# A change to a kernel

A Trainium2 kernel in raw Bass. Each change is traced through the code before it is run; then its result is given, and at the end why.

## The inputs

From the reference program:

~~~python
D_MODEL = 1024
BATCH = 1
SEQ = 256
DEPTH = 2
N_MIXERS = 2
N_REC_LAYERS = (DEPTH + 1) // 2
N_ATT_LAYERS = DEPTH // 2
EPS = 1e-6
D_RNN = D_MODEL
RG_BLOCKS = 4
RG_BW = D_RNN // RG_BLOCKS
CONV_W = 4
RG_C = 8.0
H_ATT = 16
D_QK = 64
D_V = 64
D_LAT = 128
H_IDX = 8
D_IDX = 64
TOPK_MAX = 256
Q_BLOCK = 128
ATT_SCALE = D_QK ** -0.5
IDX_W_SCALE = (H_IDX ** -0.5) * (D_IDX ** -0.5)
ATT_IN_SPLITS = [H_ATT * D_QK,
                 H_ATT * D_QK + D_LAT,
                 H_ATT * D_QK + D_LAT + H_IDX * D_IDX,
                 H_ATT * D_QK + D_LAT + H_IDX * D_IDX + D_IDX]
ATT_IN_DIM = ATT_IN_SPLITS[-1] + H_IDX
NUM_BUCKETS = 32
MAX_DISTANCE = 128
MAX_EXACT = NUM_BUCKETS // 2
D_FF = 4 * D_MODEL
DEPTH_2 = 1
GRID_W = 64
CTX_LEN = 256
D_BRANCH = D_MODEL // 2
NA_HEAD_DIM = 64
NA_HEADS = D_BRANCH // NA_HEAD_DIM
WIN_ROWS = 8
WIN_COLS = 16
Q_COLS = 16
BAND_COLS = min(Q_COLS + WIN_COLS, GRID_W)
SHORT_CONV_W = 3
CONF_CONV_W = 31
N_BRANCH = 3
NEG_INF = -1e30
def setup_inputs(seed=0):
    out = dict(first_inputs(seed))
    for name, value in second_inputs(seed + 1).items():
        if name != "x":
            out[name + "_2"] = value
    return out
def setup_inputs(seed=0):
    import zlib
    import numpy as np
    out = dict(_drawn_inputs(seed))
    spreads = {}
    factors = {'rec_b_a': 8.0,
     'rec_b_x': 8.0,
     'att_kv_norm_g': 7.488,
     'ctx_2': 2.742,
     'q_norm_g_2': 8.0,
     'k_norm_g_2': 8.0,
     'rpb_2': 52.912,
     'conv_conf_b_2': 8.0,
     'ln_conf_g_2': 5.851,
     'ln_conf_b_2': 25.811}
    for name, (base, spread) in spreads.items():
        noise = np.random.default_rng([zlib.crc32(name.encode()), seed]).standard_normal(out[name].shape)
        drawn = base * np.exp(spread * noise) if base else spread * noise
        out[name] = __import__('jax').numpy.asarray(drawn.astype(out[name].dtype))
    for name, factor in factors.items():
        out[name] = (out[name] * factor).astype(out[name].dtype)
    return out
~~~

## The kernel

This version passes the check below. Parts that the changes do not touch are left out, as marked.

~~~python
from contextlib import ExitStack
import numpy as np
import concourse.bass as bass
from concourse import mybir
F32 = mybir.dt.float32
F32R = mybir.dt.float32r
ACT = mybir.ActivationFunctionType
ALU = mybir.AluOpType
P = 128
S = 256
D = 1024
DT = D // P
FF = 4 * D
FT = FF // P
EPS = 1e-6
QB = S // P
CONV_W = 4
RG_C = 8.0
H1, DH = 16, 64
LAT = 128
H_IDX, D_IDX = 8, 64
TOPK = 64
NB = 32
RLEN = S + P
IDX_SCALE = (H_IDX ** -0.5) * (D_IDX ** -0.5)
ATT_SCALE = DH ** -0.5
DB = 512
BT = DB // P
H2 = 8
GRID_W, ROWS, WIN_COLS = 64, S // 64, 16
RPB_R, RPB_C = 15, 31
CC_W = 31
SC_W = 3
MASKED = -1e30
TAKEN = -3e38
# ... lines 36 to 42 left out
U0 = {}
_u = 0
for _n, _c in STAGES:
    U0[_n] = _u
# ... lines 47 to 53 stand in the diff
_u = 0
for _n, _c in FILLS:
    F0[_n] = _u
# ... lines 57 to 78 left out
    def link(self, ins):
        self(ins)
        self.wait()
def quads(eng, u0, u1, body):
# ... lines 83 to 86 left out
    full = (u1 - u) // 4
    if full >= 2:
        with eng.Fori(u // 4, u // 4 + full) as q:
            for r in range(4):
                body(q, r)
        u += 4 * full
# ... lines 93 to 99 stand in the diff
            return scope.enter_context(nc.sbuf_tensor(name, shape, dt))
        def sem(name):
            return ctx.enter_context(nc.semaphore(name))
# ... lines 103 to 106 left out
        xh = sb("xh", [P, 12, S], F32R)
        xl = sb("xl", [P, 12, S], F32R)
# ... lines 109 to 115 stand in the diff
        rctx = sb("rctx", [P, S])
        sqt = sb("sqt", [P, 2, S])
# ... lines 118 to 126 left out
        hcl = sb("hcl", [P, DT, S], F32R)
        with ExitStack() as room5:
# ... lines 129 to 141 stand in the diff
            pT2 = sb("pT2", [P, 2, 512], F32, room5)
            nm2 = sb("nm2", [P, 2], F32, room5)
            den2 = sb("den2", [P, 2], F32, room5)
            rden2 = sb("rden2", [P, 2], F32, room5)
# ... lines 146 to 151 left out
            ca = sb("ca", [P, BT, S], F32, room5)
# ... lines 153 to 157 left out
        qsq = (cu, cz, bz)
        with ExitStack() as room:
            xr = sb("xr", [P, DT, S + CONV_W - 1], F32, room)
# ... lines 161 to 163 left out
            gate = sb("gate", [P, DT, S], F32, room)
# ... lines 165 to 171 left out
            relt = sb("relt", [H1, RLEN], F32, room)
# ... lines 173 to 178 left out
        with ExitStack() as room:
            ci = sb("ci", [P, 6, S], F32, room)
            qT = sb("qT", [P, DT, S], F32, room)
            kT = sb("kT", [P, DT, S], F32, room)
            V = sb("V", [P, QB, D], F32, room)
# ... lines 184 to 186 left out
            cn = sb("cn", [P, S], F32, room)
            cnh = sb("cnh", [P, S], F32R, room)
            cnl = sb("cnl", [P, S], F32R, room)
# ... lines 190 to 193 left out
            rtok = sb("rtok", [P, QB], F32, room)
            caus = sb("caus", [P, P + S], F32, room)
            amask = sb("amask", [P, P + S], F32, room)
            rl = sb("rl", [P, 2, 512], F32, room)
# ... lines 198 to 205 stand in the diff
            rden = sb("rden", [P, 2, 4], F32, room)
        bank = [ctx.enter_context(nc.psum_tensor(f"bank{i}", [P, 512], F32)) for i in range(8)]
        LOGIT = (bank[4], bank[5])
        TURN = bank[6]
        OUTB = bank[7]
# ... lines 211 to 222 stand in the diff
        S_ = {n: sem(n) for n in names}
        s_raw = [sem(f"raw_loaded{i}") for i in range(4)]
        s_adaw = [sem(f"ada_loaded{i}") for i in range(2)]
        s_bl = [sem(f"bias_loaded{i}") for i in range(2)]
        def col(name, i=0, n=1):
            return cols[:, C0[name] + i:C0[name] + i + n]
        def wide(ap, n=2):
            return ap.unsqueeze(1).to_broadcast([P, n, S])
        def two(b):
            return b[:, :].rearrange("p (a n) -> p a n", a=2)
# ... lines 233 to 235 left out
        GROUPS = [(0, 4 * i, 4, e, P) for i in range(2) for e in range(2)] + \
                 [(1, 2 * i, 2, e, S) for i in range(4) for e in range(2)]
        NG = len(GROUPS)
        NG2 = 2 * H2
# ... lines 240 to 255 left out
        def _(pool):
# ... lines 257 to 290 left out
            def squares_by_tile(k, f0, before=None, after=None):
                zero_acc(k)
                for m in range(DT):
                    if before:
                        before(m)
                    pool.wait_ge(S_["bank_emptied"], f0 + m + 1)
                    add_squares(x[:, m], sqt[:, 0], acc[:, m % 2], m == DT - 1)
                    if after:
# ... lines 299 to 305 stand in the diff
                                ALU.mult).then_inc(S_["ixc_ready"], 1)
            squares_by_pair(x, 1, lambda j: pool.wait_ge(S_["bank_emptied"], F0["rec_out"] + j + 1),
                            after=lambda j: load_ada(2 + j))
            def mlp_squares(name):
                u0, f0 = U0["up" + name], F0["up" + name]
                def square(q, r):
                    pool.wait_ge(S_["bank_emptied"], q * 4 + (r + 1 - u0 + f0))
                    G.tensor_tensor(sqb[:, r % 2], tq[:, r % 2], tq[:, r % 2], ALU.mult).then_inc(S_["h_square"], 1)
# ... lines 314 to 317 left out
            pool.wait_ge(S_["chunk_used"], 2 * U0["up0"])
            pool.dma_start(cx[:], ctx_in).then_inc(S_["ctx_loaded"], 16)
            squares_by_tile(2, F0["down0"], after=lambda m: [load_ada(i) for i in (2 * m + 10, 2 * m + 11) if i < ADA_M])
# ... lines 321 to 331 stand in the diff
                if m == 0:
                    pool.wait_ge(S_["rstd_ready"], 4)
                G.tensor_tensor(cx[:, m], cx[:, m], rctx[:], ALU.mult).then_inc(S_["ctx_scaled"], 1)
# ... lines 335 to 352 stand in the diff
            G.memset(cvp[:, :, S + 1:S + 2], 0.0).then_inc(S_["borders5_ready"], 1)
            G.memset(up[:, :, 0:CC_W // 2], 0.0).then_inc(S_["borders5_ready"], 1)
            G.memset(up[:, :, S + CC_W // 2:], 0.0).then_inc(S_["borders5_ready"], 1)
            squares_by_pair(x, 6, lambda j: pool.wait_ge(S_["x1_ready"], 2 * j + 2))
# ... lines 357 to 364 stand in the diff
            G.tensor_tensor(bb[:], bb[:], bc[:], ALU.mult).then_inc(S_["yb_ready"], 1)
            pool.wait_ge(S_["outs2_copied"], NG2)
            G.tensor_tensor(oT[:], oT[:], za[:], ALU.mult).then_inc(S_["ya_ready"], 1)
            pool.wait_ge(S_["conf_centred"], 1)
            G.tensor_tensor(ca[:], cu[:], cu[:], ALU.mult).then_inc(S_["conf_squared"], 1)
        @block.tensor
        def _(pe):
            mmul = nc.tensor.matmul
            def acc3(dst, slot, off, rh, rlo, start, stop):
                hi, lo = whi[:, slot, off:off + P], wlo[:, slot, off:off + P]
# ... lines 375 to 379 left out
            def emptied(n, s="bank_emptied"):
                if not (isinstance(n, int) and n < 2):
                    pe.wait_ge(S_[s], n - 1)
# ... lines 383 to 398 left out
            def stage(name, rhs, skip=0, n=None, **kw):
                n = NUNITS[name] - skip if n is None else n
                gemm(U0[name] + skip, n, F0[name] + skip, rhs, **kw)
# ... lines 402 to 477 left out
            mmul(TURN[:, 0:S], ones[:], csq[:], start=True, stop=True).then_inc(S_["c_sum"], 1)
            def dots(g):
                b, j, lo = g // 4, g % 4 // 2, 64 * (g % 2)
                nk = P if b == 0 else S
                if g >= 2:
                    pe.wait_ge(S_["dots_relu"], g - 1)
                for i in range(2):
# ... lines 485 to 528 stand in the diff
                if g:
                    pe.wait_ge(S_[copied], g)
                for i in range(4):
                    mm = nc.tensor.transpose(TURN[:, i * P:(i + 1) * P], src[:, g % depth, i * P:(i + 1) * P], ident)
                mm.then_inc(S_[done], 1)
            def outs(g):
                b, t0, nh, e, nk = GROUPS[g]
                pe.wait_ge(S_["turned_copied"], g + 1)
                if g:
                    pe.wait_ge(S_["outs_lo"], g)
                for i in range(nh):
                    for kb in range(nk // P):
                        mm = mmul(OUTB[:, i * P:(i + 1) * P], V[:, kb, (t0 + i) * P:(t0 + i + 1) * P],
                                  pT[:, g % 2, i * nk + kb * P:i * nk + (kb + 1) * P],
# ... lines 543 to 558 stand in the diff
            stage("ck", hcs, n=1, first_wait=lambda k: pe.wait_ge(S_["ctx_lo"], k + 1))
            square_sum(5)
            stage("ck", hcs, skip=1)
            def values(name, rh, rlo, unit):
                u, f0 = U0[name] + unit, F0[name]
                if unit == 0:
                    pe.wait_ge(S_["bank_emptied"], f0)
                for c in range(2):
                    chunk_ready(0, 0, 2 * u + c)
                    sl = (2 * u + c) % 4
                    for i in range(2):
                        k = 4 * unit + 2 * c + i
                        wh, wl = whi[:, sl, i * 512:(i + 1) * 512], wlo[:, sl, i * 512:(i + 1) * 512]
                        for b in range(QB):
# ... lines 573 to 576 left out
                            mm = mmul(dst, rlo[:, k, tok], wh, start=False, stop=k == DT - 1)
                    mm.then_inc(S_["chunk_used"], 1)
# ... lines 579 to 581 left out
            stage("k", xs, first_wait=lambda k: pe.wait_ge(S_["h5_lo"], k + 1))
# ... lines 583 to 602 stand in the diff
                if g == 0:
# ... lines 604 to 612 stand in the diff
                if g:
                    pe.wait_ge(S_["outs2_copied"], g)
                for kb in range(4):
                    mm = mmul(OUTB[:, 0:P], vv[:, kb, (h // 2) * P:(h // 2 + 1) * P], pT2[:, g % 2, kb * P:(kb + 1) * P],
                              start=kb == 0, stop=kb == 3)
                mm.then_inc(S_["outs2_full"], 1)
# ... lines 619 to 650 left out
            for i, name in enumerate(("out_a", "out_b", "out_c")):
                pe.wait_ge(S_["ys_lo"], i + 1)
                for j in range(4):
                    emptied(F0[name] + j)
                    C = 2 * U0[name] + j
# ... lines 656 to 670 left out
        def _(act):
# ... lines 672 to 685 left out
            def ahead(u):
                next_split(u // 4, u % 4)
# ... lines 688 to 792 left out
            for g in range(8):
# ... lines 794 to 799 left out
                A(rl[:, g % 2, 0:2 * n], LOGIT[g % 2][:, 0:2 * n], ACT.Relu).then_inc(S_["dots_relu"], 1)
                if g == 0:
                    act.wait_ge(S_["c_normed"], 1)
# ... lines 803 to 817 stand in the diff
                act.wait_ge(S_["probs_turned"], g + 1)
# ... lines 819 to 832 stand in the diff
            for j in range(4):
                ahead(U0["att_out"] + j)
                act.wait_ge(S_["bank_emptied"], F0["att_out"] + j + 1)
# ... lines 836 to 843 left out
            for t in range(DT):
                act.wait_ge(S_["h5_ready"], t + 1)
                A(xh[:, t], x5(t), ACT.Copy).then_inc(S_["h5_hi"], 1)
            ahead(U0["cv"] + 1)
# ... lines 848 to 856 stand in the diff
                    act.wait_ge(S_["probs2_turned"], g - 2)
                if g >= 2:
                    act.wait_ge(S_["probs2_ready"], g - 1)
                A(pt2[:, g % 3], lt2[:, g % 2], ACT.Exp, scale=-1.0, bias=nm2[:, g % 2:g % 2 + 1],
                  accum_out=den2[:, g % 2:g % 2 + 1]).then_inc(S_["exp2_ready"], 1)
            def copy_turned2(g):
                act.wait_ge(S_["probs2_turned"], g + 1)
# ... lines 864 to 892 left out
            for i in range(5):
# ... lines 894 to 900 stand in the diff
                empty("gates", i, gt, ACT.Sigmoid)
                if i == 7:
                    act.wait_ge(S_["conf_var"], 1)
                    A(rt[:], OUTB[:, 0:S], ACT.Sqrt, bias=eps[:], scale=1.0 / DB).then_inc(S_["conf_root"], 1)
# ... lines 905 to 909 left out
            act.wait_ge(S_["chunk_used"], 2 * U0["out_a"])
# ... lines 911 to 922 left out
        def _(dve):
# ... lines 924 to 936 left out
            def ahead(u):
                next_split(u // 4, u % 4)
# ... lines 939 to 942 left out
            def rstd(k, dst):
                dve.wait_ge(S_["root_ready"], k + 1)
                V_.reciprocal(dst, rt[:]).then_inc(S_["rstd_ready"], 1)
                dve.wait_ge(S_["rstd_ready"], k + 1)
            def full(u, c=1):
                dve.wait_ge(S_["chunk_used"], 2 * u + c + 1)
            def emptied(ins):
                ins.then_inc(S_["bank_emptied"], 1)
# ... lines 951 to 963 left out
            V_.tensor_scalar(lamt[:, 0], lamt[:, 1], -2.0 * RG_C, None, ALU.mult).then_inc(S_["lam_ready"], 1)
            V_.tensor_scalar(lamt[:, 4], lamt[:, 1], RG_C, None, ALU.mult).then_inc(S_["lam_ready"], 1)
            V_.tensor_scalar(lamt[:, 5], lamt[:, 1], -RG_C, None, ALU.mult).then_inc(S_["lam_ready"], 1)
# ... lines 967 to 1131 left out
                emptied(V_.tensor_tensor(ci[:, 2 * j:2 * j + 2], two(bank[(F0["lat"] + j) % 2]), wide(R[:, 0]), ALU.mult))
            dve.wait_ge(S_["wi_psum"], 1)
            ch.link(V_.tensor_scalar(rtok[:], OUTB[:, 16:16 + QB], IDX_SCALE, None, ALU.mult))
            for b in range(QB):
                ch(V_.tensor_scalar(wi[:, b], OUTB[:, 8 * b:8 * b + 8], rtok[:, b:b + 1], None, ALU.mult))
            ch.wait()
            dve.wait_ge(S_["c_root"], 1)
# ... lines 1139 to 1148 stand in the diff
                    h = 2 * (2 * (g % 4 // 2) + i) + g % 2
                    prev = (caus[:, 0:P] if b == 0 else caus[:, P:P + S]) if h == 0 else dst
                    ins = V_.scalar_tensor_tensor(dst, rl[:, g % 2, i * n:(i + 1) * n], wi[:, b, h:h + 1], prev,
                                                  ALU.mult, ALU.add)
                    if i:
                        ins.then_inc(S_["dots_used"], 1)
# ... lines 1155 to 1194 stand in the diff
                b, t0, nh, e, nk = GROUPS[g]
                dve.wait_ge(S_["exp_ready"], g + 1)
# ... lines 1197 to 1203 stand in the diff
                dve.wait_ge(S_["outs_hi"], g + 1)
                ps, t, tok = slice(64 * e, 64 * e + 64), slice(t0, t0 + nh), slice(b * P, (b + 1) * P)
# ... lines 1206 to 1218 stand in the diff
                x_lo(2 * j, "g_mlp1", 24 + 2 * j + 1)
                x_lo(2 * j + 1, "g_mlp1", 24 + 2 * j + 2)
            def ctx_lo(m):
                dve.wait_ge(S_["ctx_hi"], m + 1)
                V_.tensor_tensor(hcl[:, m], cx[:, m], hch[:, m].bitcast(F32), ALU.subtract).then_inc(S_["ctx_lo"], 1)
# ... lines 1224 to 1229 left out
            def copy_out(name, j, dst):
                full(U0[name] + j)
                emptied(V_.tensor_copy(dst, two(bank[(F0[name] + j) % 2])))
            copy_out("ck", 0, kk[:, 0:2, S:2 * S])
            ahead(U0["ck"] + 1)
            copy_out("ck", 1, kk[:, 2:4, S:2 * S])
            ahead(U0["cv"])
            rstd(6, R[:, 1])
# ... lines 1238 to 1244 stand in the diff
                    h5_lo(t - 1)
# ... lines 1246 to 1257 left out
            copy_values("v", 0)
# ... lines 1259 to 1283 stand in the diff
                V_.tensor_scalar(pt2[:, g % 3], pt2[:, g % 3], rden2[:, g % 2:g % 2 + 1], None, ALU.mult)\
                    .then_inc(S_["probs2_ready"], 1)
# ... lines 1286 to 1307 left out
            for name in ("cg", "za", "cz", "bb", "bc", "bv", "bz"):
                for i in range(2):
# ... lines 1310 to 1312 left out
                    if name == "bb":
                        copy_out(name, i, bb[:, t2])
                    if name == "bc":
                        copy_out(name, i, bc[:, t2])
# ... lines 1317 to 1323 stand in the diff
                    if name == "cg" and i == 1:
                        pass
# ... lines 1326 to 1333 stand in the diff
            dve.wait_ge(S_["bank_emptied"], F0["bv"] + 2)
            for k in range(SC_W):
                for t in range(BT):
# ... lines 1337 to 1340 left out
                    ins = V_.scalar_tensor_tensor(bc[:, t], cvp[:, t, k:k + S], wk, bc[:, t], ALU.mult, ALU.add)
# ... lines 1342 to 1413 left out
def bucket(dist):
    import math
    n = np.maximum(dist, 0)
    nf = np.maximum(n, 1).astype(np.float32)
    large = 16 + (np.log(nf / np.float32(16)) / np.float32(math.log(128 / 16)) * np.float32(16)).astype(np.int32)
# ... lines 1419 to 1436 stand in the diff
def lay_weights(i):
    g = {}
    w_in = i["rec_w_in"][0]
    g["xr"], gate = tiles(w_in[:, D:]), tiles(w_in[:, :D])
# ... lines 1441 to 1443 left out
    g["rec_out"] = tiles(i["rec_w_out"][0])
# ... lines 1445 to 1449 left out
    g["lat"] = tiles(np.concatenate([wa[:, qe:qie], wa[:, qie:kie], wa[:, qie:kie]], 1))
# ... lines 1451 to 1461 left out
    g["q2"], g["ca"], g["cg"], g["za"], g["cz"] = (tiles(part(n)) for n in (0, 8, 9, 3, 10))
# ... lines 1463 to 1469 left out
def lay_cols(i):
# ... lines 1471 to 1473 left out
    parts = {"g_mix0": i["norm_mix_g"][0], "g_mlp0": i["norm_mlp_g"][0], "g_mix1": i["norm_mix_g"][1],
# ... lines 1475 to 1477 left out
             "q_g": np.tile(i["q_norm_g_2"][0], 2), "k_g": np.tile(i["k_norm_g_2"][0], 2),
             "short_w": i["conv_short_w_2"][0], "conf_w": i["conv_conf_w_2"][0], "conf_b": i["conv_conf_b_2"][0],
             "ln_g": i["ln_conf_g_2"][0], "ln_b": i["ln_conf_b_2"][0]}
    return np.ascontiguousarray(np.concatenate([c(parts[n]) for n, _ in COLS], 1))
def by_feature(a):
    return np.ascontiguousarray(np.asarray(a).reshape(S, DT, P).transpose(2, 1, 0))
def kernel(**inputs):
# ... lines 1485 to 1491 stand in the diff
        "weights": lay_weights(i), "ada_w": np.ascontiguousarray(ada), "x_in": by_feature(i["x"][0]),
# ... lines 1493 to 1504 stand in the diff
    return np.ascontiguousarray(r.results[0]["out"].transpose(2, 1, 0).reshape(1, S, D))
~~~

## The check

Each version is built for the chip and then run in the instruction-level simulator with its race detector on. The run must end, and the outputs must be finite and agree with the reference within bounds. A version can fail by a data race, a semaphore race, a deadlock, NaN or inf, wrong values, a read of memory that it has not written, or a refusal by the build. The simulator fills memory that was never written with NaN and refuses most reads of bytes that still belong to an earlier tile.

## Change 1, to the kernel above

~~~diff
--- before.py
+++ after.py
@@ -47,7 +47,7 @@
     _u += _c
 UNITS = _u
 NUNITS = dict(STAGES)
-FILLS = [("xr", 4), ("gate", 4), ("rec_out", 4), ("up0", 16), ("down0", 8), ("lat", 3), ("q", 4), ("ukuv", 8),
+FILLS = [("xr", 4), ("gate", 4), ("rec_out", 4), ("up0", 16), ("down0", 8), ("lat", 3), ("q", 4),
          ("att_out", 4), ("up1", 16), ("down1", 8), ("ck", 2), ("cv", 2), ("k", 2), ("v", 2), ("q2", 2), ("ca", 2),
          ("bb", 2), ("bc", 2), ("bv", 2), ("out_a", 4), ("out_b", 4), ("out_c", 4), ("w_o2", 4)]
 F0 = {}
@@ -93,7 +93,7 @@
     while u < u1:
         body(u // 4, u % 4)
         u += 1
-def build(nc, w, ada_w, x_in, ctx_in, cond_in, cols_in, wi_in, relb_in, rpb_in, c_sq, c_caus, c_oh, c_grp, c_grpT, c_col,
+def build(nc, w, ada_w, x_in, ctx_in, cond_in, cols_in, wi_in, relb_in, rpb_in, c_sq, c_caus, c_oh, c_col,
           rel_scratch, out):
     with ExitStack() as ctx:
         def sb(name, shape, dt=F32, scope=ctx):
@@ -109,7 +109,7 @@
         cols = sb("cols", [P, NCOLS])
         ones = sb("ones", [P, P])
         sq2 = sb("sq2", [P, 2, P])
-        ident, flip = sq2[:, 0], sq2[:, 1]
+        ident, halves = sq2[:, 0], sq2[:, 1]
         eps = sb("eps", [P, 1])
         rt = sb("rt", [P, S])
         R = sb("R", [P, 2, S])
@@ -129,13 +129,10 @@
             with ExitStack() as room:
                 q2 = sb("q2", [P, BT, S], F32, room)
                 kk = sb("kk", [P, BT, 2 * S], F32, room)
-                grpT = sb("grpT", [24, 12, P], F32, room)
-                rq = sb("rq", [24, S], F32, room)
-                rqi = sb("rqi", [24, S], F32, room)
-                bl = sb("bl", [P, 2, 2, S], F32, room)
+                rq = sb("rq", [P, 2, 2, S], F32, room)
+                bl = sb("bl", [P, 2, 2, 2 * S], F32, room)
             gt = sb("gt", [P, 3 * DT, S], F32, room5)
             vv = sb("vv", [P, 4, DB], F32, room5)
-            grp = sb("grp", [P, 12, 24], F32, room5)
             colm = sb("colm", [P, S], F32, room5)
             lt2 = sb("lt2", [P, 2, 512], F32, room5)
             pt2 = sb("pt2", [P, 3, 512], F32, room5)
@@ -198,8 +195,9 @@
             score = sb("score", [P, P + S], F32, room)
             m8 = sb("m8", [P, 8], F32, room)
             relB = sb("relB", [P, H1, S], F32, room)
+            bm = sb("bm", [P, 2, 512], F32, room)
             lt = sb("lt", [P, 2, 512], F32, room)
-            pt = sb("pt", [P, 2, 512], F32, room)
+            pt = sb("pt", [P, 3, 512], F32, room)
             pT = sb("pT", [P, 2, 512], F32, room)
             nm = sb("nm", [P, 2, 4], F32, room)
             den = sb("den", [P, 2, 4], F32, room)
@@ -211,12 +209,12 @@
         names = """x_loaded cols_loaded consts_loaded rel_loaded w_hi_ready w_lo_ready chunk_used bank_emptied
             act_bank_emptied ada_used ada_summed cond_loaded cond_ready ones_ready x_hi_ready x_lo_ready
             squares_summed sum_in_psum root_ready rstd_ready dve_chain act_chain pool_chain rel_psum rel_table
-            rel_stored rel_bias_loaded gate_ready conv_ready conv_hi conv_lo rg_bank_read lam_parts lam_ready
+            rel_stored rel_bias_loaded mask_ready bias_ready bias2_ready k_full v_full kv_emptied gate_ready conv_ready conv_hi conv_lo rg_bank_read lam_parts lam_ready
             decay_ready ixc_ready one_minus_a2 rg_scale y_ready y_hi y_lo h_hi h_square h_lo wi_loaded wi_hi wi_lo
             wi_psum c_square c_sum c_root c_normed c_hi c_lo dots_full dots_relu dots_used logits_full logits_read
             exp_ready probs_ready probs_turned turned_copied outs_full outs_hi outs_lo ctx_loaded ctx_scaled
             ctx_modulated ctx_hi ctx_lo x1_ready x1_scaled h5_ready h5_hi h5_lo consts5_loaded qk_squared qk_sums
-            qk_root qk_rstd qk_spread qk_normed logits2_full logits2_read exp2_ready probs2_ready probs2_turned
+            qk_root qk_normed logits2_full logits2_read exp2_ready probs2_ready probs2_turned
             turned2_copied outs2_full outs2_copied conf_in conf_conv conf_sum conf_centred conf_squared conf_var
             conf_root conf_normed conf_act cv_ready short_conv yb_ready ya_ready yc_ready ys_hi ys_lo merged_ready
             merged_hi merged_lo out_ready out_stored borders_ready borders5_ready""".split()
@@ -299,7 +297,8 @@
                         after(m)
             squares_by_pair(x, 0, lambda j: pool.wait_ge(S_["x_loaded"], 16))
             pool.wait_ge(S_["rel_table"], 1)
-            pool.dma_start(rel_scratch, relt[:]).then_inc(S_["rel_stored"], 16)
+            pool.dma_start(rel_scratch.rearrange("p h j -> h p j"), relt[:].unsqueeze(1).to_broadcast([H1, P, RLEN]))\
+                .then_inc(S_["rel_stored"], 16)
             for n in range(4):
                 pool.wait_ge(S_["rg_bank_read"], 8 + 2 * n + 2)
                 G.tensor_tensor(iu[:, 2 * n:2 * n + 2], iu[:, 2 * n:2 * n + 2], xc[:, 2 * n:2 * n + 2],
@@ -321,11 +320,20 @@
             pool.wait_ge(S_["rel_stored"], 16)
             pool.dma_start(wiw[:], wi_in).then_inc(S_["wi_loaded"], 16)
             pool.dma_start(caus[:], c_caus).then_inc(S_["wi_loaded"], 16)
-            pool.dma_start(relB[:], bass.AP(tensor=rel_scratch.tensor, offset=0,
-                                            ap=[[1, P], [RLEN, H1], [1, S]])).then_inc(S_["rel_bias_loaded"], 16)
+            pool.dma_start(relB[:], bass.AP(tensor=rel_scratch.tensor, offset=P - 1,
+                                            ap=[[H1 * RLEN - 1, P], [RLEN, H1], [1, S]])).then_inc(S_["rel_bias_loaded"], 16)
             pool.wait_ge(S_["bank_emptied"], F0["lat"] + 1)
             G.tensor_tensor(csq[:], ci[:, 0], ci[:, 0], ALU.mult).then_inc(S_["c_square"], 1)
             squares_by_pair(cx, 3, lambda j: pool.wait_ge(S_["ctx_loaded"], 16))
+            pool.wait_ge(S_["rel_bias_loaded"], 16)
+            for g in range(NG):
+                b, t0, nh, e, nk = GROUPS[g]
+                pool.wait_ge(S_["mask_ready"], b + 1)
+                if g >= 2:
+                    pool.wait_ge(S_["logits_read"], g - 1)
+                am = amask[:, 0:P] if b == 0 else amask[:, P:P + S]
+                G.tensor_tensor(bm[:, g % 2].rearrange("p (h k) -> p h k", h=nh), relB[:, 2 * t0 + e:2 * (t0 + nh):2, S - nk:S],
+                                am.unsqueeze(1).to_broadcast([P, nh, nk]), ALU.add).then_inc(S_["bias_ready"], 1)
             squares_by_pair(x, 4, lambda j: pool.wait_ge(S_["bank_emptied"], F0["att_out"] + j + 1))
             mlp_squares("1")
             def scale_ctx(m):
@@ -335,18 +343,21 @@
             squares_by_tile(5, F0["down1"], scale_ctx)
             pool.wait_ge(S_["ctx_modulated"], DT)
             pool.wait_ge(S_["ctx_lo"], DT)
-            for dst, src in ((grp[:], c_grp), (grpT[:], c_grpT), (colm[:], c_col)):
-                pool.dma_start(dst, src).then_inc(S_["consts5_loaded"], 16)
+            pool.dma_start(colm[:], c_col).then_inc(S_["consts5_loaded"], 16)
             def load_bias(h):
                 if h >= 2:
-                    pool.wait_ge(S_["logits2_full"], 2 * (h - 1))
+                    pool.wait_ge(S_["logits2_read"], 2 * (h - 1))
                 for qr in range(ROWS):
-                    p0 = 64 * (1 - qr % 2)
+                    p0 = GRID_W * (qr % 2)
                     pool.dma_start(
-                        bl[p0:p0 + 64, h % 2, qr // 2].rearrange("p (r c) -> p r c", c=GRID_W),
-                        bass.AP(tensor=rpb_in.tensor,
-                                offset=h * RPB_R * RPB_C + (7 - qr) * RPB_C + WIN_COLS - 1 - (GRID_W - 1),
-                                ap=[[1, GRID_W], [RPB_C, ROWS], [1, GRID_W]])).then_inc(s_bl[h % 2], 16)
+                        bl[p0:p0 + GRID_W, h % 2, qr // 2, 0:S].rearrange("p (r c) -> p r c", c=GRID_W),
+                        bass.AP(tensor=rpb_in.tensor, offset=(h * RPB_R + 7 - qr) * RPB_C + WIN_COLS - 1,
+                                ap=[[H2 * RPB_R * RPB_C - 1, GRID_W], [RPB_C, ROWS], [1, GRID_W]])).then_inc(s_bl[h % 2], 16)
+            def mask_bias(h):
+                pool.wait_ge(s_bl[h % 2], 64 * (h // 2 + 1))
+                G.tensor_tensor(bl[:, h % 2, :, 0:S], bl[:, h % 2, :, 0:S], wide(colm[:]), ALU.add)\
+                    .then_inc(S_["bias2_ready"], 1)
+            G.memset(bl[:, :, :, S:2 * S], 0.0).then_inc(S_["borders5_ready"], 1)
             load_bias(0)
             load_bias(1)
             G.memset(cvp[:, :, 0:1], 0.0).then_inc(S_["borders5_ready"], 1)
@@ -357,8 +368,12 @@
             for i, (src, name) in enumerate(((kk[:, :, S:2 * S], "ck"), (kk[:, :, 0:S], "k"), (q2[:], "q2"))):
                 pool.wait_ge(S_["bank_emptied"], F0[name] + 2)
                 G.tensor_tensor(qsq[i][:], src, src, ALU.mult).then_inc(S_["qk_squared"], 1)
+            pool.wait_ge(S_["consts5_loaded"], 16)
+            mask_bias(0)
+            mask_bias(1)
             for h in range(2, H2):
                 load_bias(h)
+                mask_bias(h)
             pool.wait_ge(S_["act_bank_emptied"], G0["bz"] + 2)
             ch.link(G.tensor_tensor(bb[:], bb[:], bz[:], ALU.mult))
             pool.wait_ge(S_["short_conv"], BT)
@@ -485,44 +500,45 @@
                     mm = mmul(LOGIT[g % 2][:, i * nk:(i + 1) * nk], ci[lo:lo + 64, 1 + 2 * j + i, b * P:(b + 1) * P],
                               ci[lo:lo + 64, 5, 0:nk], start=True, stop=True)
                 mm.then_inc(S_["dots_full"], 1)
+            pe.wait_ge(S_["bank_emptied"], F0["lat"] + 3)
             for j in range(4):
-                stage("q", xs, skip=j, n=1)
-                if j == 0:
-                    pe.wait_ge(S_["bank_emptied"], F0["lat"] + 3)
                 dots(2 * j)
                 dots(2 * j + 1)
+                stage("q", xs, skip=j, n=1)
             pe.wait_ge(S_["c_root"], 1)
             square_sum(3)
-            u, f0 = U0["ukuv"], F0["ukuv"]
+            u = U0["ukuv"]
             pe.wait_ge(S_["c_lo"], 1)
-            pe.wait_ge(S_["bank_emptied"], f0)
+            pe.wait_ge(S_["bank_emptied"], F0["q"] + 4)
             chunk_ready(0, 0, 2 * u)
             for j in range(DT):
                 mm = acc3(bank[j // 2][:, (j % 2) * S:(j % 2 + 1) * S], (2 * u) % 4, j * P, cnh[:], cnl[:], True, True)
+                if j in (1, 3, 5):
+                    mm.then_inc(S_["k_full"], 1)
             mm.then_inc(S_["chunk_used"], 1)
             chunk_ready(0, 0, 2 * u + 1)
             sl = (2 * u + 1) % 4
             for b in range(QB):
                 for hf in range(2):
-                    pe.wait_ge(S_["bank_emptied"], f0 + 2 * b + hf + 1)
+                    pe.wait_ge(S_["kv_emptied"], 2 * b + hf + 1)
                     dst = bank[2 * b + hf][:, :]
                     tok = slice(b * P, (b + 1) * P)
                     wh, wl = whi[:, sl, hf * 512:(hf + 1) * 512], wlo[:, sl, hf * 512:(hf + 1) * 512]
                     mmul(dst, cnh[:, tok], wh, start=True, stop=False)
                     mmul(dst, cnl[:, tok], wh, start=False, stop=False)
                     mm = mmul(dst, cnh[:, tok], wl, start=False, stop=True)
+                    if 2 * b + hf < 3:
+                        mm.then_inc(S_["v_full"], 1)
             mm.then_inc(S_["chunk_used"], 1)
             def logits(g):
                 b, t0, nh, e, nk = GROUPS[g]
                 dst = LOGIT[g % 2]
                 if g >= 2:
                     pe.wait_ge(S_["logits_read"], g - 1)
-                mmul(dst[:, :].rearrange("p (h k) -> p h k", h=nh), flip, relB[:, 2 * t0 + e:2 * (t0 + nh):2, S - nk:S],
-                     start=True, stop=False)
                 for i in range(nh):
                     lo = 64 * e
                     mm = mmul(dst[:, i * nk:(i + 1) * nk], qT[lo:lo + 64, t0 + i, b * P:(b + 1) * P],
-                              kT[lo:lo + 64, t0 + i, 0:nk], start=False, stop=i == nh - 1)
+                              kT[lo:lo + 64, t0 + i, 0:nk], start=True, stop=True)
                 mm.then_inc(S_["logits_full"], 1)
             def turn(src, depth, ready, copied, done, g):
                 pe.wait_ge(S_[ready], g + 1)
@@ -543,16 +559,17 @@
                                   start=kb == 0, stop=kb == nk // P - 1)
                 mm.then_inc(S_["outs_full"], 1)
             pe.wait_ge(S_["consts_loaded"], 16)
-            pe.wait_ge(S_["rel_bias_loaded"], 16)
-            pe.wait_ge(S_["bank_emptied"], f0 + 8)
+            pe.wait_ge(S_["kv_emptied"], 4)
             pe.wait_ge(S_["root_ready"], 4)
-            for g in range(NG + 2):
+            for g in range(NG + 3):
                 if g < NG:
                     logits(g)
-                if 1 <= g <= NG:
-                    turn(pt, 2, "probs_ready", "turned_copied", "probs_turned", g - 1)
-                if g >= 2:
-                    outs(g - 2)
+                if 2 <= g < NG + 2:
+                    turn(pt, 3, "probs_ready", "turned_copied", "probs_turned", g - 2)
+                if g == 3:
+                    pe.wait_ge(S_["kv_emptied"], 8)
+                if g >= 3:
+                    outs(g - 3)
             pe.wait_ge(S_["outs_lo"], NG)
             stage("att_out", hcs)
             mlp("1", 1, 4)
@@ -583,20 +600,19 @@
             values("v", xh, xl, 0)
             values("v", xh, xl, 1)
             stage("q2", xs)
-            pe.wait_ge(S_["consts5_loaded"], 48)
-            for j in range(12):
-                if j % 4 == 0:
-                    pe.wait_ge(S_["qk_squared"], j // 4 + 1)
-                mm = mmul(OUTB[0:24, 0:S], grp[:, j], qsq[j // 4][:, j % 4], start=j == 0, stop=j == 11)
-            mm.then_inc(S_["qk_sums"], 1)
+            def head_sums(i):
+                pe.wait_ge(S_["qk_squared"], i // 2 + 1)
+                if i >= 2:
+                    pe.wait_ge(S_["qk_root"], i - 1)
+                for e in range(2):
+                    mm = mmul(bank[2 + i % 2][:, e * S:(e + 1) * S], halves, qsq[i // 2][:, 2 * (i % 2) + e],
+                              start=True, stop=True)
+                mm.then_inc(S_["qk_sums"], 1)
+            for i in range(4):
+                head_sums(i)
             stage("ca", xs, n=1)
-            pe.wait_ge(S_["qk_rstd"], 1)
-            for i in range(6):
-                if i >= 2:
-                    pe.wait_ge(S_["qk_normed"], i - 1)
-                for e in range(2):
-                    mm = mmul(bank[2 + i % 2][:, e * S:(e + 1) * S], grpT[:, 2 * i + e], rqi[:], start=True, stop=True)
-                mm.then_inc(S_["qk_spread"], 1)
+            head_sums(4)
+            head_sums(5)
             def logits2(g):
                 h, b = g // 2, g % 2
                 dst, lo = LOGIT[g % 2], 64 * (h % 2)
@@ -604,9 +620,8 @@
                     pe.wait_ge(S_["qk_normed"], 6)
                 if g >= 2:
                     pe.wait_ge(S_["logits2_read"], g - 1)
-                mmul(dst[:, :], q2[lo:lo + 64, h // 2, b * P:(b + 1) * P], kk[lo:lo + 64, h // 2], start=True, stop=False)
-                pe.wait_ge(s_bl[h % 2], 64 * (h // 2 + 1))
-                mmul(dst[:, 0:S], flip, bl[:, h % 2, b], start=False, stop=True).then_inc(S_["logits2_full"], 1)
+                mmul(dst[:, :], q2[lo:lo + 64, h // 2, b * P:(b + 1) * P], kk[lo:lo + 64, h // 2], start=True, stop=True)\
+                    .then_inc(S_["logits2_full"], 1)
             def outs2(g):
                 h = g // 2
                 pe.wait_ge(S_["turned2_copied"], g + 1)
@@ -803,15 +818,28 @@
                     A(cnh[:], cn[:], ACT.Copy).then_inc(S_["c_hi"], 1)
             root(3)
             ahead(U0["ukuv"])
+            for j in range(4):
+                if j < 3:
+                    act.wait_ge(S_["k_full"], j + 1)
+                else:
+                    act.wait_ge(S_["chunk_used"], 2 * U0["ukuv"] + 1)
+                A(kT[:, 2 * j:2 * j + 2], two(bank[j]), ACT.Copy).then_inc(S_["kv_emptied"], 1)
+            for j in range(4):
+                if j < 3:
+                    act.wait_ge(S_["v_full"], j + 1)
+                else:
+                    act.wait_ge(S_["chunk_used"], 2 * U0["ukuv"] + 2)
+                A(V[:, j // 2, (j % 2) * 512:(j % 2 + 1) * 512], bank[j][:, :], ACT.Copy).then_inc(S_["kv_emptied"], 1)
             def softmax(g):
                 b, t0, nh, e, nk = GROUPS[g]
                 act.wait_ge(S_["logits_read"], g + 1)
                 for i in range(nh):
+                    if g >= 3 and i == 0:
+                        act.wait_ge(S_["probs_turned"], g - 2)
                     if g >= 2 and i == 0:
-                        act.wait_ge(S_["probs_turned"], g - 1)
                         act.wait_ge(S_["probs_ready"], g - 1)
                     sl = slice(i * nk, (i + 1) * nk)
-                    ins = A(pt[:, g % 2, sl], lt[:, g % 2, sl], ACT.Exp, scale=-1.0, bias=nm[:, g % 2, i:i + 1],
+                    ins = A(pt[:, g % 3, sl], lt[:, g % 2, sl], ACT.Exp, scale=-1.0, bias=nm[:, g % 2, i:i + 1],
                             accum_out=den[:, g % 2, i:i + 1])
                 ins.then_inc(S_["exp_ready"], 1)
             def copy_turned(g):
@@ -819,14 +847,14 @@
                 if g >= 2:
                     act.wait_ge(S_["outs_full"], g - 1)
                 A(pT[:, g % 2], TURN[:, :], ACT.Copy).then_inc(S_["turned_copied"], 1)
-            for g in range(NG + 2):
+            for g in range(NG + 3):
                 if g < NG:
                     softmax(g)
-                if 1 <= g <= NG:
-                    copy_turned(g - 1)
-                if g >= 2:
-                    act.wait_ge(S_["outs_full"], g - 1)
-                    b, t0, nh, e, nk = GROUPS[g - 2]
+                if 2 <= g < NG + 2:
+                    copy_turned(g - 2)
+                if g >= 3:
+                    act.wait_ge(S_["outs_full"], g - 2)
+                    b, t0, nh, e, nk = GROUPS[g - 3]
                     ps = slice(64 * e, 64 * e + 64)
                     A(hch[ps, t0:t0 + nh, b * P:(b + 1) * P], OUTB[ps, 0:nh * P].rearrange("p (a n) -> p a n", n=P),
                       ACT.Copy).then_inc(S_["outs_hi"], 1)
@@ -848,9 +876,16 @@
             for name in ("k", "v", "q2"):
                 for i in range(2):
                     ahead(U0[name] + i)
-            act.wait_ge(S_["qk_sums"], 1)
-            A(rq[:], OUTB[0:24, 0:S], ACT.Sqrt, bias=eps[0:24], scale=1.0 / 64).then_inc(S_["qk_root"], 1)
+            def head_roots(i):
+                act.wait_ge(S_["qk_sums"], i + 1)
+                if i >= 2:
+                    act.wait_ge(S_["qk_normed"], i - 1)
+                A(rq[:, i % 2], two(bank[2 + i % 2]), ACT.Sqrt, bias=eps[:], scale=1.0 / 64).then_inc(S_["qk_root"], 1)
+            for i in range(4):
+                head_roots(i)
             ahead(U0["ca"])
+            head_roots(4)
+            head_roots(5)
             def softmax2(g):
                 act.wait_ge(S_["logits2_read"], g + 1)
                 if g >= 3:
@@ -894,7 +929,7 @@
                 ahead(U0["gates"] + i)
                 attend(U0["gates"] + i)
                 if i == 0:
-                    act.wait_ge(S_["logits2_full"], NG2)
+                    act.wait_ge(S_["logits2_read"], NG2)
                 empty("gates", i, gt, ACT.Sigmoid)
             for i in range(5, 12):
                 ahead(U0["gates"] + i)
@@ -1139,10 +1174,8 @@
             ch.link(V_.reciprocal(cri[:], crt[:]))
             V_.scalar_tensor_tensor(cn[:], ci[:, 0], col("kv_g"), cri[:], ALU.mult, ALU.mult)\
                 .then_inc(S_["c_normed"], 1)
-            for g in range(8):
+            def scores(g):
                 b, n = (0, P) if g < 4 else (1, S)
-                if g % 2 == 0:
-                    ahead(U0["q"] + g // 2)
                 dst = score[:, 0:P] if b == 0 else score[:, P:P + S]
                 dve.wait_ge(S_["dots_relu"], g + 1)
                 for i in range(2):
@@ -1155,40 +1188,40 @@
                         dve.wait_ge(S_["dots_used"], g + 1)
                     else:
                         ch.link(ins)
-                if g == 0:
-                    dve.wait_ge(S_["c_hi"], 1)
-                    V_.tensor_tensor(cnl[:], cn[:], cnh[:].bitcast(F32), ALU.subtract).then_inc(S_["c_lo"], 1)
-                if g % 2:
-                    j = g // 2
-                    full(U0["q"] + j)
-                    emptied(V_.scalar_tensor_tensor(qT[:, 2 * j:2 * j + 2], two(bank[(F0["q"] + j) % 2]), ATT_SCALE,
-                                                    wide(R[:, 0]), ALU.mult, ALU.mult))
-            rstd(3, rctx[:])
-            ahead(U0["ukuv"])
-            full(U0["ukuv"], 0)
-            for j in range(4):
-                emptied(V_.tensor_copy(kT[:, 2 * j:2 * j + 2], two(bank[j])))
-            full(U0["ukuv"], 1)
-            for j in range(4):
-                emptied(V_.tensor_copy(V[:, j // 2, (j % 2) * 512:(j % 2 + 1) * 512], bank[j][:, :]))
-            for b in range(QB):
+            def topk(b, i0, i1):
                 dst = score[:, 0:P] if b == 0 else score[:, P:P + S]
                 am = amask[:, 0:P] if b == 0 else amask[:, P:P + S]
                 cs = caus[:, 0:P] if b == 0 else caus[:, P:P + S]
-                for i in range(TOPK // 8):
+                for i in range(i0, i1):
                     ch.link(V_.max(m8[:], dst))
                     ch.link(V_.match_replace(dst, m8[:], dst, TAKEN))
-                ch.link(V_.tensor_scalar(am, dst, 0.5 * TAKEN, MASKED, ALU.is_gt, ALU.mult))
-                ch.link(V_.tensor_tensor(am, am, cs, ALU.add))
+                if i1 == TOPK // 8:
+                    ch.link(V_.tensor_scalar(am, dst, 0.5 * TAKEN, MASKED, ALU.is_gt, ALU.mult))
+                    V_.tensor_tensor(am, am, cs, ALU.add).then_inc(S_["mask_ready"], 1)
+            for j in range(4):
+                scores(2 * j)
+                if j == 0:
+                    dve.wait_ge(S_["c_hi"], 1)
+                    V_.tensor_tensor(cnl[:], cn[:], cnh[:].bitcast(F32), ALU.subtract).then_inc(S_["c_lo"], 1)
+                scores(2 * j + 1)
+                ahead(U0["q"] + j)
+                if j in (1, 2):
+                    topk(0, 4 * (j - 1), 4 * j)
+                full(U0["q"] + j)
+                emptied(V_.scalar_tensor_tensor(qT[:, 2 * j:2 * j + 2], two(bank[(F0["q"] + j) % 2]), ATT_SCALE,
+                                                wide(R[:, 0]), ALU.mult, ALU.mult))
+            rstd(3, rctx[:])
+            ahead(U0["ukuv"])
+            topk(1, 0, 4)
             def read_logits(g):
                 b, t0, nh, e, nk = GROUPS[g]
                 dve.wait_ge(S_["logits_full"], g + 1)
                 if g >= 2:
                     dve.wait_ge(S_["exp_ready"], g - 1)
-                am = amask[:, 0:P] if b == 0 else amask[:, P:P + S]
+                dve.wait_ge(S_["bias_ready"], g + 1)
                 for i in range(nh):
                     sl = slice(i * nk, (i + 1) * nk)
-                    ins = V_.tensor_tensor_reduce(lt[:, g % 2, sl], LOGIT[g % 2][:, sl], am, -1.0, 3e38, ALU.add,
+                    ins = V_.tensor_tensor_reduce(lt[:, g % 2, sl], LOGIT[g % 2][:, sl], bm[:, g % 2, sl], -1.0, 3e38, ALU.add,
                                                   ALU.min, nm[:, g % 2, i:i + 1])
                 ins.then_inc(S_["logits_read"], 1)
             def norm_probs(g):
@@ -1197,7 +1230,7 @@
                 ch.link(V_.reciprocal(rden[:, g % 2, 0:nh], den[:, g % 2, 0:nh]))
                 for i in range(nh):
                     sl = slice(i * nk, (i + 1) * nk)
-                    ins = V_.tensor_scalar(pt[:, g % 2, sl], pt[:, g % 2, sl], rden[:, g % 2, i:i + 1], None, ALU.mult)
+                    ins = V_.tensor_scalar(pt[:, g % 3, sl], pt[:, g % 3, sl], rden[:, g % 2, i:i + 1], None, ALU.mult)
                 ins.then_inc(S_["probs_ready"], 1)
             def outs_lo(g):
                 b, t0, nh, e, nk = GROUPS[g]
@@ -1206,13 +1239,15 @@
                 ins = V_.tensor_tensor(hcl[ps, t, tok], OUTB[ps, 0:nh * P].rearrange("p (a n) -> p a n", n=P),
                                        hch[ps, t, tok].bitcast(F32), ALU.subtract)
                 ins.then_inc(S_["outs_lo"], 1)
-            for g in range(NG + 2):
+            for g in range(NG + 3):
                 if g < NG:
                     read_logits(g)
                 if 1 <= g <= NG:
                     norm_probs(g - 1)
-                if g >= 2:
-                    outs_lo(g - 2)
+                if g < 4:
+                    topk(1, 4 + g, 5 + g)
+                if g >= 3:
+                    outs_lo(g - 3)
             for j in range(4):
                 ahead(U0["att_out"] + j)
                 add_to_x("att_out", j, x[:, 2 * j:2 * j + 2])
@@ -1238,7 +1273,7 @@
             dve.wait_ge(S_["x1_ready"], DT)
             for t in range(DT):
                 if t == 0:
-                    dve.wait_ge(S_["consts5_loaded"], 48)
+                    dve.wait_ge(S_["consts5_loaded"], 16)
                 ch.link(V_.scalar_tensor_tensor(x5(t), x[:, t], gs[:, t, 0:1], R[:, 1], ALU.mult, ALU.mult))
                 V_.tensor_scalar(x5(t), x5(t), ada[:, t, 0:1], None, ALU.add).then_inc(S_["h5_ready"], 1)
                 if t:
@@ -1259,25 +1294,27 @@
             for i in range(2):
                 ahead(U0["q2"] + i)
                 copy_out("q2", i, q2[:, 2 * i:2 * i + 2])
-            ahead(U0["ca"])
-            copy_out("ca", 0, ca[:, 0:2])
-            dve.wait_ge(S_["qk_root"], 1)
-            V_.reciprocal(rqi[:], rq[:]).then_inc(S_["qk_rstd"], 1)
-            for i in range(6):
-                dve.wait_ge(S_["qk_spread"], i + 1)
+            def head_norms(i):
+                dve.wait_ge(S_["qk_root"], i + 1)
+                ch.link(V_.reciprocal(rq[:, i % 2], rq[:, i % 2]))
                 e = 2 * (i % 2)
                 dst = (kk[:, e:e + 2, S:2 * S], kk[:, e:e + 2, 0:S], q2[:, e:e + 2])[i // 2]
                 g = qg8[:] if i >= 4 else col("k_g")
-                V_.scalar_tensor_tensor(dst, dst, g, two(bank[2 + i % 2]), ALU.mult, ALU.mult)\
-                    .then_inc(S_["qk_normed"], 1)
+                V_.scalar_tensor_tensor(dst, dst, g, rq[:, i % 2], ALU.mult, ALU.mult).then_inc(S_["qk_normed"], 1)
+            for i in range(4):
+                head_norms(i)
+            ahead(U0["ca"])
+            copy_out("ca", 0, ca[:, 0:2])
+            head_norms(4)
+            head_norms(5)
             def read_logits2(g):
                 dve.wait_ge(S_["logits2_full"], g + 1)
                 if g >= 2:
                     dve.wait_ge(S_["exp2_ready"], g - 1)
-                lg = LOGIT[g % 2]
-                ch.link(V_.tensor_tensor(lg[:, 0:S], lg[:, 0:S], colm[:], ALU.add))
-                V_.tensor_scalar(lt2[:, g % 2], lg[:, :], -1.0, None, ALU.mult, ALU.min,
-                                 accum_out=nm2[:, g % 2:g % 2 + 1]).then_inc(S_["logits2_read"], 1)
+                h, b = g // 2, g % 2
+                dve.wait_ge(S_["bias2_ready"], h + 1)
+                V_.tensor_tensor_reduce(lt2[:, g % 2], LOGIT[g % 2][:, :], bl[:, h % 2, b], -1.0, 3e38, ALU.add,
+                                        ALU.min, nm2[:, g % 2:g % 2 + 1]).then_inc(S_["logits2_read"], 1)
             def norm_probs2(g):
                 dve.wait_ge(S_["exp2_ready"], g + 1)
                 ch.link(V_.reciprocal(rden2[:, g % 2:g % 2 + 1], den2[:, g % 2:g % 2 + 1]))
@@ -1317,7 +1354,7 @@
                     if name == "bv":
                         full(u)
                         if i == 0:
-                            dve.wait_ge(S_["borders5_ready"], 4)
+                            dve.wait_ge(S_["borders5_ready"], 5)
                             dve.wait_ge(S_["bank_emptied"], F0["bc"] + 2)
                         emptied(V_.tensor_tensor(cvp[:, t2, 1:S + 1], bc[:, t2], two(bank[(F0[name] + i) % 2]), ALU.mult))
                     attend(u)
@@ -1326,8 +1363,8 @@
                     if name == "za" and i == 0:
                         dve.wait_ge(S_["act_bank_emptied"], G0["cg"] + 2)
                         dve.wait_ge(S_["bank_emptied"], F0["ca"] + 2)
-                        dve.wait_ge(S_["borders5_ready"], 4)
-                        dve.wait_ge(S_["qk_sums"], 1)
+                        dve.wait_ge(S_["borders5_ready"], 5)
+                        dve.wait_ge(S_["qk_sums"], 2)
                         ch.link(V_.tensor_tensor(up[:, :, CC_W // 2:CC_W // 2 + S], ca[:], cg[:], ALU.mult))
                     if u >= U0["za"]:
                         conf_taps(8)
@@ -1419,18 +1456,14 @@
     return np.where(n < 16, n, np.minimum(large, NB - 1))
 def constants():
     ar = np.arange
-    sq = np.stack([np.eye(P), np.eye(P)[::-1]], 1).astype(np.float32)
+    sq = np.stack([np.eye(P), np.kron(np.eye(2), np.ones((DH, DH)))], 1).astype(np.float32)
     caus = np.concatenate([np.where(ar(P)[None] <= ar(P)[:, None], 0, MASKED),
                            np.where(ar(S)[None] <= P + ar(P)[:, None], 0, MASKED)], 1).astype(np.float32)
     oh = (bucket(S - 1 - ar(RLEN))[None] == ar(NB)[:, None]).astype(np.float32)
-    grp = np.zeros((P, 12, 24), np.float32)
-    for j in range(12):
-        grp[0:64, j, 2 * j] = 1
-        grp[64:, j, 2 * j + 1] = 1
     qc, kc = ar(P)[:, None] % GRID_W, ar(S)[None] % GRID_W
     start = np.clip(qc - WIN_COLS // 2, 0, GRID_W - WIN_COLS)
     colm = np.where((kc >= start) & (kc < start + WIN_COLS), 0, MASKED).astype(np.float32)
-    return sq, caus, oh, grp, np.ascontiguousarray(grp.transpose(2, 1, 0)), colm
+    return sq, caus, oh, colm
 def tiles(a, m=None):
     K, N = a.shape
     return a.reshape(K // P, P, N // S, 2, P).transpose(2, 1, 3, 0, 4).reshape(N // S, P, -1)
@@ -1485,7 +1518,7 @@
     import concourse.bacc as bacc
     from concourse.bass_utils import run_bass_kernel_spmd as run
     i = {k: np.asarray(v) for k, v in inputs.items()}
-    sq, caus, oh, grp, grpT, colm = constants()
+    sq, caus, oh, colm = constants()
     wi0 = D + LAT + 512 + 64
     ada = np.roll(i["w_ada_2"][0].T.reshape(ADA_M, P, D), DT, 0)
     arrays = {
@@ -1493,12 +1526,12 @@
         "ctx_in": by_feature(i["ctx_2"][0]),
         "cond_in": np.stack([i["c_2"][0], i["c_ctx_2"]]), "cols_in": lay_cols(i),
         "wi_in": np.ascontiguousarray(i["att_w_in"][0][:, wi0:].reshape(DT, P, H_IDX).transpose(1, 0, 2)),
-        "relb_in": np.ascontiguousarray(i["rel_bias"]), "rpb_in": np.ascontiguousarray(i["rpb_2"]),
-        "c_sq": sq, "c_caus": caus, "c_oh": oh, "c_grp": grp, "c_grpT": grpT, "c_col": colm,
+        "relb_in": np.ascontiguousarray(i["rel_bias"]), "rpb_in": np.tile(i["rpb_2"], (GRID_W, 1, 1, 1)),
+        "c_sq": sq, "c_caus": caus, "c_oh": oh, "c_col": colm,
     }
     nc = bacc.Bacc("TRN2", target_bir_lowering=False, num_devices=1)
     args = [nc.dram_tensor(k, v.shape, F32, kind="ExternalInput").ap() for k, v in arrays.items()]
-    scratch = nc.dram_tensor("rel_scratch", (H1, RLEN), F32, kind="Internal").ap()
+    scratch = nc.dram_tensor("rel_scratch", (P, H1, RLEN), F32, kind="Internal").ap()
     out = nc.dram_tensor("out", (P, DT, S), F32, kind="ExternalOutput").ap()
     build(nc, *args, scratch, out)
     r = run(nc, [arrays], core_ids=[0])
~~~

### Trace

1. Hunks in order.
- FILLS loses `("ukuv", 8)`, so F0 from `att_out` onward drops by 8.
- `flip` becomes `halves`. `grp`, `grpT` and `rqi` go. `rq` becomes [P,2,2,S] and `bl` [P,2,2,2S].
- `bm` is added and `pt` gets three slots.
- Semaphores `mask_ready`, `bias_ready`, `bias2_ready`, `k_full`, `v_full` and `kv_emptied` are added; `qk_rstd` and `qk_spread` go.
- `rel_scratch` becomes [P,H1,RLEN], with new `relB` addressing.
- Pool builds `bm`, the masked `bl` and its zero half.
- PE issues `dots` before `q`. `ukuv` is emptied by ACT, and the bias matmuls go.
- The first attention has a turn lag of 2 and an outs lag of 3.
- Head sums use `halves` and banks 2 and 3.
- ACT and DVE change to match; the gate wait moves to `logits2_read`.
- Constants and the tiled `rpb_in` change.

2. Fill parity. Bank choice is `(F0[name] + j) % 2`. Eight is even, so every later parity stays. The old count also ordered banks 0–3. `ukuv` now waits for `F0["q"] + 4`. ACT empties K into `kv_emptied` 1..4, and V's unit n waits for n+1 before overwriting bank n. At g=3 PE waits for 8, ahead of `outs(0)` and `att_out`. Both the banks and V are covered.

3. Does ACT read K before the last matmul of its bank? j=1,3,5 raise `k_full` to 1,2,3, and bank 3 is met by `chunk_used`. PE matmuls finish in program order, as the Trainium skill's TensorE page states, so one increment covers a pair. While PE fills bank 1, ACT reads bank 0, a different bank.

4. Dots before q. PE waits for lat+3, then runs dots 0 and 1, then q0; DVE scores 0 and 1, then empties q0. Middle trip j=2: dots 4 waits for `dots_relu` 3, and q2 waits for an emptying that DVE made at j=1. Rows of b=0 finish at g=3, j=1, so `topk(0,0,4)` at j=1 and `(0,4,8)` at j=2 come after them. `topk(1,0,4)` follows g=7. LOGIT reuse at `logits(0)` and `logits(1)` has no wait of its own, yet q's last emptying follows DVE's wait for `dots_relu` 8, and PE waited for it. Closed.

5. Mask and `bm`. `mask_ready` reaches 1 before the attention and 2 at DVE tick 3 through `topk(1,7,8)`. Pool g=4 needs 2 and `logits_read` 3; DVE reads g=4 only after tick 3, so no circle forms. The slot `bm[g%2]` is rewritten after `logits_read` g-1, when g-2 has been read. Sums stay near -2e30, hence finite. The amask halves are disjoint, so topk(1) does not touch what Pool reads for b=0.

6. Three-slot `pt`. At g=3 ACT waits for `probs_turned` 1, the turn of slot 0. That turn is PE tick 2, needing `norm_probs(0)` at DVE tick 1. Last group g=11: turn at tick 13, outs at tick 14 = NG+2. `den[g%2]` is still guarded by `probs_ready` g-1. `outs(g)` waits for `outs_lo` g, written at the previous DVE tick. No cycle.

7. `relB`. The store writes every partition copy once; the middle step-0 source is a read broadcast with h in dim 0. The load takes p·(H1·RLEN−1)+127, so row p reads 127−p+s within its copy. The largest index is 127+255=382 < 384. This equals the flipped old rows. Pool waits for `rel_stored` before loading and for `rel_bias_loaded` before reading.

8. `bl`. The index is (h·15+7−qr+r)·31+15−qc+kc within copy qc. Its least value at h=0, qr=3, qc=63 is 76, so nothing runs under the buffer. Query row qr lands at 64·(qr%2), block qr//2, without a flip. Entries outside the window are finite and take colm's -1e30. The second half is zeroed on Pool ahead of `mask_bias`, whose completion DVE awaits as `bias2_ready`. Reload h waits for `logits2_read` 2(h−1), both reads of h−2.

9. Head norms. i=0..5 use banks 2 and 3; PE waits for `qk_root` i−1 and ACT for `qk_normed` i−1 before reusing `rq`. `halves` sums 64 rows within each half and spreads the sum, matching scale 1/64. DVE's `qk_sums` 2 covers `cu`, which is `qsq[0]`; ACT itself waits for all six before `cz` and `bz`. The in-place reciprocal is linked before its use.

10. Space. q2 4 KiB, kk 8, rq 4 and bl 8 make 24 KiB, exactly `gt`; the old set also made 24. The second room grows by 4 KiB for `bm` and 2 for `pt`; the rooms' totals cannot be formed from the printed lines.

11. Gate alias. `gt` lies over kk, q2 and bl, and bl is now read by DVE, so the wait moves to `logits2_read` NG2. Can ACT block itself? `read_logits2(15)` needs `exp2_ready` 14, thus `softmax2(13)` already issued by ACT. If `read_logits2(15)` falls on gates 0, ACT has passed that unit's `ahead`. If instead it falls on gates 1, DVE's `ahead` for that unit might need ACT's `ahead`, which stands behind the wait. Fourteen named units plus five gates make 19, while `ca`'s second unit may also carry a tick. The `attend` bodies and the lines that fix this are left out, so no cycle is established.

12. Legality. `tensor_tensor_reduce` takes one PSUM and one SBUF input. Pool touches SBUF only. Each LOGIT matmul now starts and stops alone on disjoint columns; clearing written-bits leaves its neighbour's data, by the Trainium skill's PSUM page.

13. The printed accesses are ordered, and the values agree with the old forms. The riskiest new access is DVE's read of `bl` under the later `gt` write, closed by the wait for `logits2_read` NG2; the unseen tick assignment leaves a possible deadlock. A pass is forecast, with that reservation.

Verdict before the run: it passes the check (chance of passing: 60 in 100).

### Result

The version deadlocked.

~~~text
DeadlockException: Deadlock detected!
simulate(): machine quiescent with 11 timeline(s) still parked — deadlock:
  Core 0: DVE waits for ACT, ACT waits for DVE.
  The program has branches, so an instruction said to be still to come may never run.
  Core 0: DVE is stuck at I-10089 (TensorTensor, kernel.py:965): w_hi_ready (Sem104) is 236 and must be >= 237. ACT I-8084 (Activation, kernel.py:695) would add 1, but comes 4 instructions after I-8080, where ACT is stuck; 39 more instructions would add to it.
  Core 0: ACT is stuck at I-8080 (EventSemaphore, just before kernel.py:918): logits2_read (Sem188) is 15 and must be >= 16. DVE I-10485 (ISA, kernel.py:1316) would add 1, but comes 6 instructions after I-10089, where DVE is stuck.
  Core 0: SP is stuck at I-10309 (FusedRegOps, just before kernel.py:247): w_lo_ready (Sem105) is 236 and must be >= 237. DVE I-10089 (TensorTensor, kernel.py:965) would add 1, but DVE is stuck at it; 39 more instructions would add to it.
  Core 0: PE is stuck at I-5652 (Eve
~~~

## Trying a fix

Step 11's second branch occurred: ACT stands at `logits2_read` 16, holding 15; DVE needs `w_hi_ready` 237, ACT's split four instructions later, before its sixteenth read. The message is cut at PE. Unit 0 needs only `logits2_full`; likely units 8–11 cover `bl`, so the read wait belongs after `attend`.

~~~diff
--- before.py
+++ after.py
@@ -930,6 +930,7 @@
                 attend(U0["gates"] + i)
                 if i == 0:
-                    act.wait_ge(S_["logits2_read"], NG2)
+                    act.wait_ge(S_["logits2_full"], NG2)
                 empty("gates", i, gt, ACT.Sigmoid)
+            act.wait_ge(S_["logits2_read"], NG2)
             for i in range(5, 12):
                 ahead(U0["gates"] + i)
~~~

PE's `logits2(15)` needs only `logits2_read` 14, already passed, so the first gate can proceed and ACT reaches the missing split. Units 0–4 then write at most 10 KiB, over `q2` and part of `kk`, while `bl` begins at 16 KiB if `gt` starts at `q2`. The later read wait protects it. That placement and faults hidden behind the deadlock remain the risks; no count or space changes. Chance of passing: 85 in 100.

The patched version passed the check.

The run confirms that the moved wait ends the deadlock; it was not run on a chip. The patch cures the fault and keeps the whole change; it guards `bl` from unit 5 where unit 8 would do, though `softmax2(15)` likely already awaits the same count in `attend`. The tick assignment rests on left-out lines; the layout of `bl` under `gt` is marked "likely" in the try. No other printed place needs mending.

## Why change 1 failed

The rule comes from the code and the message: an engine in program order must not wait for a count whose producer sits behind that engine's own later increment. Before the change PE alone read `bl` and raised `logits2_full`, so that count protected the bytes under `gt` and needed only DVE's earlier reads. A chip would hang too (not run): the semaphore waits themselves form the cycle.

The trace in hindsight. Step 11 went wrong. It framed the right cycle, "DVE's `ahead` for that unit might need ACT's `ahead`, which stands behind the wait", then left it as not established because a second `ca` unit "may also carry a tick".

The printed lines favoured the cycle. The seven names from `"cg"` to `"bz"` give 14 ticks and `for i in range(5)` on gates gives five: 19. With `ca`'s second unit as tick 0 they make 20 = NG2 + 4. Counting from 0, gates 0 is tick 15 and gates 1 is tick 16, so `read_logits2(15)`, if one tick after `logits2(15)`, likely falls behind DVE's `ahead` for gates 1.

The step also never laid `bl` out inside `gt`. If `gt` starts where `q2` did, its offset of 16 KiB means that the read wait was not needed at i = 0; the patched version, which passed with that wait after the first five units, agrees.

Step 13 then called that same wait the line that closes the risk. Step 4 has a slip that did not decide the run: it says that q2 waits for an emptying made at j=1, but the printed `emptied(n)` waits for `n - 1`, so fill `F0["q"] + 2` likely needs only the count `F0["q"] + 1`, which DVE's emptying at j=0 reaches.

To carry over. When a wait moves from one engine's semaphore to a later one's, locate the producer of the last count in its engine's order, and check that nothing before it needs an increment that the waiting engine issues after the wait.
